# A change to a kernel

A Trainium2 kernel in raw Bass. Each change is traced through the code before it is run; then its result is given, and at the end why.

## The inputs

From the reference program:

~~~python
D_MODEL = 1024
BATCH = 1
SEQ = 512
DEPTH = 1
N_META = 16
HEAD_DIM = 64
SWA_Q_HEADS = D_MODEL // (2 * HEAD_DIM)
SWA_KV_HEADS = max(SWA_Q_HEADS // 4, 1)
SWA_GROUP = SWA_Q_HEADS // SWA_KV_HEADS
FOX_HEADS = D_MODEL // (2 * HEAD_DIM)
SWA_Q_W = SWA_Q_HEADS * HEAD_DIM
SWA_KV_W = SWA_KV_HEADS * HEAD_DIM
FOX_W = FOX_HEADS * HEAD_DIM
D_MIX = SWA_Q_W + FOX_W
OFF_QA = SWA_Q_W
OFF_KA = OFF_QA + SWA_KV_W
OFF_VA = OFF_KA + SWA_KV_W
OFF_QB = OFF_VA + FOX_W
OFF_KB = OFF_QB + FOX_W
OFF_VB = OFF_KB + FOX_W
D_PROJ = OFF_VB + FOX_HEADS
WINDOW = 128
BLOCK = 128
N_BUCKETS = 32
MAX_DISTANCE = 128
D_FF = -(-8 * D_MODEL // (3 * 256)) * 256
EPS = 1e-6
NEG_INF = -1e30
DEPTH_2 = 2
CONF_WIDTH = 512
CONF_KERNEL = 31
SC_WIDTH = 512
SC_KERNEL = 3
MLA_HEADS = 8
QK_NOPE = 64
QK_ROPE = 32
V_HEAD = 64
Q_LORA = 384
KV_LORA = 256
MLA_WIDTH = MLA_HEADS * V_HEAD
ROPE_THETA = 10000.0
Q_BLOCK = 128
N_BRANCH = 3
LN_EPS = 1e-5
RMS_EPS = 1e-6
ADA_SCALE = 0.5
def setup_inputs(seed=0):
    out = dict(first_inputs(seed))
    for name, value in second_inputs(seed + 1).items():
        if name != "x":
            out[name + "_2"] = value
    return out
def setup_inputs(seed=0):
    import zlib
    import numpy as np
    out = dict(_drawn_inputs(seed))
    spreads = {}
    factors = {'sinks': 8.0,
     'b_ada_2': 4.742,
     'conv_a_w_2': 3.335,
     'conv_a_b_2': 8.0,
     'ln_a_g_2': 8.0,
     'ln_a_b_2': 8.0,
     'w_a_out_2': 3.112,
     'q_norm_g_2': 8.0,
     'kv_norm_g_2': 8.0,
     'w_uq_2': 8.0,
     'w_ukv_2': 5.327,
     'w_c_out_2': 5.282}
    for name, (base, spread) in spreads.items():
        noise = np.random.default_rng([zlib.crc32(name.encode()), seed]).standard_normal(out[name].shape)
        drawn = base * np.exp(spread * noise) if base else spread * noise
        out[name] = __import__('jax').numpy.asarray(drawn.astype(out[name].dtype))
    for name, factor in factors.items():
        out[name] = (out[name] * factor).astype(out[name].dtype)
    return out
~~~

## The kernel

This version passes the check below. Parts that the changes do not touch are left out, as marked.

~~~python
import math
from contextlib import ExitStack
import numpy as np
import concourse.bass as bass
from concourse import mybir
ALU = mybir.AluOpType
ACT = mybir.ActivationFunctionType
AX = mybir.AxisListType
F32 = mybir.dt.float32
F32R = mybir.dt.float32r
I32 = mybir.dt.int32
P = 128
T = 512
NM = 16
D = 1024
KD = D // P
DH = 64
HEADS = 8
FF = 2816
KF = FF // P
NB = T // P
LAYERS = 2
CA, TAPS, CB = 512, 31, 3
KC = CA // P
BIG = 1e30
DEEPNORM_ALPHA = (2 * LAYERS) ** 0.25
MLA_SCALE = (64 + 32) ** -0.5
# ... lines 28 to 33 left out
S_IN, S_OUT, S_GU, S_DOWN = 0, 9, 13, 35
SLOTS1 = 46
# ... lines 36 to 38 left out
N_SLOTS = SLOTS1 + LAYERS * SLOTS2
ROW_W, ROW_M = 384, 272
ROW = ROW_W + ROW_M
V_BADA, V_CAW = 0, 24
V_CAB = V_CAW + KC * TAPS
V_LAG, V_LAB = V_CAB + KC, V_CAB + 2 * KC
# ... lines 45 to 51 left out
class Tally:
    def __init__(self, base=0):
        self.base, self.n = base, 0
    def add(self, k=1):
        self.n += k
    def val(self, extra=0):
        return self.base + (self.n + extra)
class Fills:
    def __init__(self, base0=0, base1=0):
        self.f = [Tally(base0), Tally(base1)]
    def take(self, b):
        self.f[b].add()
        return self.f[b].val()
class Chain:
    def __init__(self, eng, sem, base=0):
        self.eng, self.sem, self.base, self.n = eng, sem, base, 0
    def mark(self, ins):
        ins.then_inc(self.sem, 1)
        self.n += 1
        return self.n
    def need(self, mark):
# ... lines 73 to 86 stand in the diff
DENSE_STEPS = KD * (Q2_TILES + QA_TILES) + 4 * OF_TILES
FIRST_STEPS = 4
def dense_until(u):
    q2 = KD * Q2_TILES
# ... lines 91 to 99 left out
        return t, i % KD, KD, S_Q2 + t // 2, t % 2
    t = (i - n1) // 4
    return Q2_TILES + QA_TILES + t, (i - n1) % 4, 4, S_OF + t // 4, t % 4
def tiles_ended(u):
# ... lines 104 to 110 stand in the diff
        at = [base]
        def sb_at(name, shape, dt, offset):
            assert offset + 4 * int(np.prod(shape[1:])) <= nc.sbuf_usable_end // 32 * 32, name
            return nc.alloc_sbuf_tensor_at(name, shape, dt, offset=offset)
        def sb(name, shape, dt=F32, offset=None):
            if offset is not None:
                at[0] = offset
            t = sb_at(name, shape, dt, at[0])
            at[0] += (4 * int(np.prod(shape[1:])) + 31) // 32 * 32
            return t
        def sem(name):
            return ctx.enter_context(nc.semaphore(name))
        h = sb("h", [P, KD, T])
        o_xh = at[0]
        Xh = sb("Xh", [P, KD, T], F32R)
        o_xl = at[0]
        Xl = sb("Xl", [P, KD, T], F32R)
        Xf = sb_at("Xf", [P, KD, T], F32, o_xl)
# ... lines 129 to 132 left out
        ident = sb("ident", [P, P])
        ones = sb("ones", [P, P])
        mask = sb("mask", [P, NM + 384 + P])
        vec1 = sb("vec1", [P, 4 * KD])
        vec2 = sb("vec2", [P, LAYERS, NV2])
        ropec = sb("ropec", [P, 4])
        ada = sb("ada", [P, LAYERS * 24])
        eps = sb("eps", [P, 2])
        pos = sb_at("pos", [P, T], I32, at[0])
        rope_q = sb("rope_q", [P, T])
        o_sq = at[0]
        sq = sb("sq", [P, 2, T])
        acc = sb("acc", [P, T])
        R = sb("R", [P, T])
        tmp = sb("tmp", [P, 2, T])
        nmax = sb("nmax", [P, 4])
        rsum = sb("rsum", [P, 4])
# ... lines 150 to 155 stand in the diff
        Qa = sb("Qa", [P, 4, T])
        o_kb = at[0]
        Kb = sb("Kb", [P, HEADS, NM + T])
        Ka = sb("Ka", [P, NM + T])
        V = sb("V", [P, NB, 640])
        Vm = sb("Vm", [NM, 640])
        y1 = sb_at("y1", [P, KD, T], F32, o_qb)
        fox_h = [sb_at(f"fox_h{i}", [P, T], F32R, o_kb + 8 * (NM + T) * i) for i in range(4)]
        fox_l = [sb_at(f"fox_l{i}", [P, T], F32R, o_kb + 8 * (NM + T) * i + 4 * T) for i in range(4)]
        oh = [t[:, :] for t in fox_h] + [Xh[:, 4 + i, :] for i in range(4)]
        ol = [t[:, :] for t in fox_l] + [Xl[:, 4 + i, :] for i in range(4)]
# ... lines 167 to 205 left out
        act_h = sb("act_h", [P, 4, T], F32R)
        act_l = sb("act_l", [P, 4, T], F32R)
        ada_w = sb("ada_w", [P, 2, D])
        cact = sb("cact", [P, D])
        sgate = sb("sgate", [P, 2, T])
        ada_prod = sb("ada_prod", [P, D], offset=R0 + KF * 4 * T)
# ... lines 212 to 226 left out
        lat = sb("lat", [P, 5, T], offset=o_ain)
        lat_h = sb("lat_h", [P, 5, T], F32R, offset=o_pc)
        lat_l = sb("lat_l", [P, 5, T], F32R)
        krope = sb("krope", [P, 2, T])
# ... lines 231 to 247 left out
        ps = ctx.enter_context(nc.psum_tensor("ps", [P, 8 * T], F32))
        def bank(b, n=T, p0=0, p1=P, c0=0):
            return ps[p0:p1, b * T + c0:b * T + c0 + n]
        def vec(L, c):
            return vec2[:, bass.ds(L, 1), c]
        B_O, B_ST = 6, 7
# ... lines 254 to 260 left out
        w_lo_done = sem("w_lo_done")
        tile_full = sem("tile_full")
        slot_done = sem("slot_done")
        bank_read = [sem("bank_read0"), sem("bank_read1")]
# ... lines 265 to 270 stand in the diff
        lo_done = sem("lo_done")
        dve_own = sem("dve_own")
        act_own = sem("act_own")
        init_done = sem("init_done")
# ... lines 275 to 305 left out
        pt_done = sem("pt_done")
        pv_done = sem("pv_done")
        o_hi = sem("o_hi")
        o_lo = sem("o_lo")
# ... lines 310 to 316 stand in the diff
        ada_done = sem("ada_done")
        ada_copied = sem("ada_copied")
        pos_in = sem("pos_in")
        ang_done = sem("ang_done")
# ... lines 321 to 338 left out
        ln_out = sem("ln_out")
        h_scaled = sem("h_scaled")
        scratch = nc.dram_tensor("bias_scratch", (HEADS, P * ROW + ROW), F32, kind="Internal").ap()
        block = ctx.enter_context(nc.Block())
        N_CONST = 8
        @block.sync
        def _(sp):
            for i in range(4):
# ... lines 347 to 361 stand in the diff
        def _(pool):
            for dst, src in ((ident, "ident"), (mask, "mask"), (vec1, "vec1"), (vec2, "vec2"), (ropec, "ropec"),
                             (cum_tri, "cum_tri")):
                view = dst[:, :, :] if len(dst.shape) == 3 else dst[:, :]
                pool.dma_start(view, a[src]).then_inc(consts_in, 16)
            pool.dma_start(bfb[:, :], a["b_forget"].partition_broadcast(P)).then_inc(consts_in, 16)
            pool.dma_start(sinkb[:, :], a["sinks"].partition_broadcast(P)).then_inc(consts_in, 16)
            pool.dma_start(pos[:, :], a["positions"].partition_broadcast(P)).then_inc(pos_in, 16)
            def add_up(n, norm, tiles):
                if not (isinstance(norm, int) and norm == 0):
                    pool.wait_ge(consts_in, 16 * N_CONST)
                    pool.wait_ge(sum_full, norm)
                (first, s0, c0), (second, s1, c1) = tiles[:2]
                pool.wait_ge(s0, c0)
                pool.wait_ge(s1, c1)
                nc.gpsimd.tensor_tensor(acc[:, :], first, second, ALU.add).then_inc(sq_added, 2)
                for j, (src, ready, count) in enumerate(tiles[2:]):
                    pool.wait_ge(ready, count)
                    pool.wait_ge(sq_added, n + (j + 2))
                    nc.gpsimd.tensor_tensor(acc[:, :], acc[:, :], src, ALU.add).then_inc(sq_added, 1)
            def squares(k0, n, ready):
                return [(sq[:, (k0 + j) % 2, :], sq_ready, ready + (j + 1)) for j in range(n)]
            def add_squares(norm):
                add_up(KD * norm, norm, squares(0, KD, KD * norm))
# ... lines 386 to 391 left out
            def skew(dst, c0, n):
                src = scratch[:, c0:c0 + P * (ROW - 1)].rearrange("h (p r) -> p h r", r=ROW - 1)[:, :, 0:n]
                pool.dma_start(dst, src).then_inc(bias_in, 16)
            skew(bias0[:, :, 0:NM], ROW_W + P - 1 + P, NM)
            skew(bias0[:, :, NM:NM + P], P - 1 + P, P)
            skew(bias1[:, :, 0:NM], ROW_W + P - 1, NM)
            skew(bias1[:, :, NM:NM + 2 * P], P - 1, 2 * P)
            pool.wait_ge(cum_done, 2)
# ... lines 400 to 421 stand in the diff
                add_up(n, norm, squares(0, 3, nsq))
                add_up(n + 3, norm + 1, squares(1, 2, nsq + 3))
                pool.wait_ge(aug_in, 32)
                pool.wait_ge(kpe_both, L + 1)
                pool.wait_ge(sq_added, n + 5)
                pool.sem_inc(pool_step, 1)
                nc.gpsimd.tensor_copy(K[DH:P, :, :], krope[DH:P, 0:1, :].to_broadcast([DH, HEADS, T])
                                      ).then_inc(kpe_spread, 1)
                pool.wait_ge(kpe_spread, L + 1)
                add_up(n + 5, norm + 2, [(cacc[:, j, :], conv_done, KC * L + (j + 1)) for j in range(KC)])
                add_up(n + (5 + KC), norm + 3, squares(0, KC, nsq + 5))
# ... lines 433 to 437 left out
        def _(pe):
            def wait_fill(fills, b):
                v = fills.f[b].val()
                if not (isinstance(v, int) and v == 0):
                    pe.wait_ge(bank_read[b], v)
                fills.take(b)
            def mm3(o_, whi, wlo, xhi, xlo, start, stop):
                nc.tensor.matmul(o_, whi, xhi, start=start, stop=False)
                nc.tensor.matmul(o_, whi, xlo, start=False, stop=False)
                return nc.tensor.matmul(o_, wlo, xhi, start=False, stop=stop)
            def keep_busy(n, o_, cols=P):
                for _ in range(n):
                    nc.tensor.matmul(o_, ident[:, :], mask[:, 0:cols], start=True, stop=True)
            def w(g, c0, n=P):
                return w_hi[:, g % NBUF, c0:c0 + n], w_lo[:, g % NBUF, c0:c0 + n]
            def pair_tile(g, j, fills, xwait=None):
                wait_fill(fills, j)
                for k in range(KD):
                    if xwait is not None:
                        pe.wait_ge(*xwait(k))
                    whi, wlo = w(g, k * 2 * P + j * P)
                    last = mm3(bank(j), whi, wlo, Xh[:, k, :], Xl[:, k, :], k == 0, k == KD - 1)
                return last
            def meta_tile(g, j, b):
                for k in range(KD):
                    whi, wlo = w(g, k * 2 * P + j * P)
                    last = mm3(bank(b, NM), whi, wlo, Mh[:, k, :], Ml[:, k, :], k == 0, k == KD - 1)
                return last
            def pair_slot(g, fills, xwait=None):
                pe.wait_ge(w_lo_done, g + 1)
                for j in range(2):
                    last = pair_tile(g, j, fills, xwait if j == 0 else None)
                    last.then_inc(tile_full if j == 0 else slot_done, 1)
            def sums(norm, n_added):
                pe.wait_ge(sq_added, n_added)
                if not (isinstance(norm, int) and norm == 0):
                    pe.wait_ge(rt_done, norm)
                nc.tensor.matmul(bank(B_ST), ones[:, :], acc[:, :], start=True, stop=True).then_inc(sum_full, 1)
# ... lines 476 to 636 left out
            def dense(until):
                nonlocal done
                for i in range(done, until):
# ... lines 640 to 643 left out
                    if g < S_OF:
                        whi, wlo = w(g, k * 2 * P + j * P)
                        xh, xl = Xh[:, k, :], Xl[:, k, :]
                    else:
                        if tile == Q2_TILES + QA_TILES:
                            pe.wait_ge(o_lo, k + 1)
                        whi, wlo = w(g, k * T + j * P)
# ... lines 651 to 658 left out
            for b in range(2):
                pe.wait_ge(bank_read[b], fills.f[b].val())
# ... lines 661 to 670 left out
            for g in range(S_OW, S_GU):
                pe.wait_ge(w_lo_done, g + 1)
                for j in range(4):
                    wait_fill(fills, j % 2)
                    for k in range(4):
                        if g == S_OW and j == 0:
                            pe.wait_ge(o_lo, 4 + k + 1)
# ... lines 678 to 723 stand in the diff
                for s in range(2):
                    g = G + (L_UQ + s)
                    pe.wait_ge(w_lo_done, g + 1)
                    if s == 0:
                        pe.wait_ge(lo_done, split0 + (KD + 3))
                    for j in range(4):
                        wait_fill(fills, j % 2)
                        for k in range(3):
                            whi, wlo = w(g, k * 4 * P + j * P)
                            last = mm3(bank(j % 2), whi, wlo, lat_h[:, k, :], lat_l[:, k, :], k == 0, k == 2)
                        last.then_inc(slot_done if j == 3 else tile_full, 1)
                g = G + L_UKV
                pe.wait_ge(w_lo_done, g + 1)
                pe.wait_ge(lo_done, split0 + (KD + 5))
                for j in range(4):
                    wait_fill(fills, j % 2)
                    for k in range(2):
                        whi, wlo = w(g, k * 4 * P + j * P)
                        last = mm3(bank(j % 2), whi, wlo, lat_h[:, 3 + k, :], lat_l[:, 3 + k, :], k == 0, k == 1)
                    last.then_inc(tile_full, 1)
                for t in range(NB):
                    wait_fill(fills, t % 2)
                    for k in range(2):
                        whi, wlo = w(g, D + k * T, T)
# ... lines 748 to 785 left out
                def y_slot(s, yh, yl, ready):
                    pe.wait_ge(w_lo_done, G + (s + 1))
                    for j in range(4):
                        wait_fill(fills, j % 2)
                        for k in range(KC):
                            if j == 0:
                                pe.wait_ge(lo_done, split0 + (ready - KC + 1 + k))
                            whi, wlo = w(G + s, k * 4 * P + j * P)
                            last = mm3(bank(j % 2), whi, wlo, yh[:, k, :], yl[:, k, :], k == 0, k == KC - 1)
                        last.then_inc(slot_done if j == 3 else tile_full, 1)
# ... lines 796 to 801 left out
                for s in range(4):
                    pair_slot(G + (L_M + 12 + s), fills)
                    if s < 2:
                        sums(nsum + (2 + s), nadd + (5 + KC * (s + 1)))
                for s in range(2):
                    y_slot(L_M + 16 + s, ya_h, ya_l, KD + 5 + 3 * KC)
                for s in range(4):
                    pair_slot(G + (L_WO + s), fills,
                              xwait=(lambda k: (lo_done, split0 + (KD + 5 + 3 * KC + k + 1))) if s == 0 else None)
                sums(nsum + 4, nadd + (5 + 2 * KC + KD))
                sums(nsum + 5, nadd + (5 + 2 * KC + 2 * KD))
                assert fills.f[0].n == FILL2 and fills.f[1].n == FILL2, (fills.f[0].n, fills.f[1].n)
        @block.scalar
        def _(sc):
# ... lines 816 to 822 stand in the diff
                    sc.wait_ge(slot_done, g - NBUF + 1)
                c = slice(0, SLOT) if part is None else slice(part * SLOT // 4, (part + 1) * SLOT // 4)
                last = act_(w_hi[:, g % NBUF, c], w_raw[:, g % NBUF, c], ACT.Copy)
                last.then_inc(w_hi_done, 4 if part is None else 1)
            def square(src, n, k, width=D):
                if not (isinstance(n, int) and n < 2):
                    sc.wait_ge(sq_added, n - 1)
                act_(sq[:, k % 2, :], src, ACT.Square, scale=width ** -0.5).then_inc(sq_ready, 1)
            def root(norm, e=0):
                sc.wait_ge(sum_full, norm + 1)
                act_(R[:, :], bank(B_ST), ACT.Sqrt, bias=eps[:, e:e + 1]).then_inc(rt_done, 1)
            def hi(dst, n, k, src=None):
                sc.wait_ge(t_ready, n + 1)
                act_(dst, tmp[:, k % 2, :] if src is None else src, ACT.Copy).then_inc(hi_done, 1)
            def full(tf, g, last):
                if last:
                    sc.wait_ge(slot_done, g + 1)
                else:
                    tf.add()
                    sc.wait_ge(tile_full, tf.val())
# ... lines 843 to 919 left out
            def exp_unit(u):
# ... lines 921 to 923 left out
                c0 = (3 + 2 * (u % 2)) * T - (NM if not swa and b == 3 else 0)
# ... lines 925 to 943 left out
            def out_hi(i):
# ... lines 945 to 947 left out
                act_(oh[i], bank(B_O + i % 2), ACT.Copy).then_inc(o_hi, 1)
            def dense_read(t):
# ... lines 950 to 954 left out
                elif t < Q2_TILES + QA_TILES:
                    act_(Qa[:, t - Q2_TILES, :], bank(t % 2), ACT.Copy, scale=-0.125).then_inc(bank_read[t % 2], 1)
                else:
                    act_(y1[:, t - Q2_TILES - QA_TILES, :], bank(t % 2), ACT.Copy).then_inc(bank_read[t % 2], 1)
            sc.wait_ge(aug_in, 32)
            exp_unit(0)
            for u in range(UNITS):
# ... lines 962 to 965 left out
                    dense_read(t)
                if u in SPLITS:
                    slot_hi(*SPLITS[u])
# ... lines 969 to 998 stand in the diff
                    sc.wait_ge(slot_done, q + (S_DOWN - 1))
                for kk in range(2):
                    act_(act_h[:, 2 * (q % 2) + kk, :], act[:, 2 * q + kk, :], ACT.Copy).then_inc(ah_done, 1)
# ... lines 1002 to 1021 stand in the diff
                split0 = SP1 + SP2 * L
                nsum = NORM1 + NORM2 * L
                nadd = SQ1 + SQ2 * L
# ... lines 1025 to 1038 stand in the diff
                sc.wait_ge(kpe_done, L + 1)
                act_(krope[96:P, 0, :], krope[64:96, 0, :], ACT.Copy).then_inc(kpe_both, 1)
                next_hi(L_CG + 1)
                for j in range(2):
                    full(tf, G + L_CG, j == 1)
                    act_(cg[:, j, :], bank(j), ACT.Silu).then_inc(bank_read[j], 1)
                root(nsum + 1)
                for j in range(3, 5):
                    hi(lat_h[:, j, :], split0 + (KD + j), KD + j)
                next_hi(L_CG + 2)
                for j in range(2):
                    full(tf, G + (L_CG + 1), j == 1)
                    act_(cg[:, 2 + j, :], bank(j), ACT.Silu).then_inc(bank_read[j], 1)
# ... lines 1052 to 1055 left out
                for j in range(4):
                    full(tf, G + L_UKV, False)
                    for e in range(2):
                        last = act_(K[0:DH, 2 * j + e, :], bank(j % 2, T, DH * e, DH * (e + 1)), ACT.Copy,
                                    scale=-MLA_SCALE)
# ... lines 1061 to 1076 left out
                for hd in range(HEADS):
                    if hd < 6:
                        next_hi(L_A + hd + 1)
                    for b in range(NB):
                        n = P * (b + 1)
                        sc.wait_ge(max2_done, U0 + (NB * hd + b + 1))
                        act_(Pc[:, P * tri(b):P * tri(b) + n], bank(2 + b, n), ACT.Exp, scale=-1.0,
                             bias=nmax[:, b:b + 1], accum_out=rsum[:, b:b + 1]).then_inc(exp2_done, 1)
# ... lines 1085 to 1118 left out
                for s in range(4):
# ... lines 1120 to 1124 left out
                    if s == 1:
                        root(nsum + 3, 1)
                        for t in range(KC):
                            sc.wait_ge(ln_mid, (KC + KD) * L + (t + 1))
                            act_(cacc[:, t, :], cacc[:, t, :], ACT.Silu, scale=vec(L, V_LAG + t),
                                 bias=vec(L, V_LAB + t)).then_inc(ya_act, 1)
# ... lines 1131 to 1133 left out
                for s in range(2):
                    next_hi(L_M + 17 + s)
                    tf.add(3)
                    for j in range(4 * s, 4 * s + 4):
                        sc.wait_ge(t_ready, split0 + (KD + 17 + j + 1))
                        act_(Xh[:, j, :], m[:, j, :], ACT.Copy).then_inc(hi_done, 1)
# ... lines 1140 to 1146 left out
                for j in range(KD):
                    sc.wait_ge(ln_mid, (KC + KD) * L + (KC + j + 1))
                    act_(h[:, j, :], h[:, j, :], ACT.Identity, scale=vec(L, V_LG + j), bias=vec(L, V_LB + j)
                         ).then_inc(ln_out, 1)
                assert tf.n == TF2, tf.n
        @block.vector
        def _(ve):
            own = Chain(ve, dve_own)
            def tt(o_, a_, b_, op):
                return nc.vector.tensor_tensor(o_, a_, b_, op)
            def ts(o_, a_, s1, s2, op0, op1=None):
                return nc.vector.tensor_scalar(o_, a_, s1, s2, op0, op1) if op1 is not None else \
                    nc.vector.tensor_scalar(o_, a_, s1, s2, op0)
# ... lines 1160 to 1166 stand in the diff
                last = tt(w_lo[:, g % NBUF, c], w_raw[:, g % NBUF, c], w_hi[:, g % NBUF, c], ALU.subtract)
                if part in (None, 3):
                    last.then_inc(w_lo_done, 1)
            def rest(n, k, xh, xl, src=None):
                ve.wait_ge(hi_done, n + 1)
                tt(xl, tmp[:, k % 2, :] if src is None else src, xh, ALU.subtract).then_inc(lo_done, 1)
            def split(items, n0, k0):
                for i, (pre, _, _) in enumerate(items):
                    if not (isinstance(n0, int) and n0 + i < 2):
                        ve.wait_ge(lo_done, n0 + (i - 1))
                    pre(tmp[:, (k0 + i) % 2, :]).then_inc(t_ready, 1)
# ... lines 1178 to 1180 left out
            def split_input(pre, n0):
                for j in range(KD):
                    pre(Xf[:, j, :], j).then_inc(t_ready, 1)
                    if j:
                        rest(n0 + (j - 1), 0, Xh[:, j - 1, :], Xl[:, j - 1, :], src=Xf[:, j - 1, :])
                rest(n0 + (KD - 1), 0, Xh[:, KD - 1, :], Xl[:, KD - 1, :], src=Xf[:, KD - 1, :])
            def inv_root(norm):
                ve.wait_ge(rt_done, norm + 1)
                own.link(nc.vector.reciprocal(R[:, :], R[:, :]))
            def full(tf, g, last):
                if last:
                    ve.wait_ge(slot_done, g + 1)
                else:
                    tf.add()
                    ve.wait_ge(tile_full, tf.val())
# ... lines 1196 to 1276 left out
            def max_unit(u):
# ... lines 1278 to 1287 left out
                c0 = (3 + 2 * (u % 2)) * T - (NM if u < UNITS // 2 and b == 3 else 0)
# ... lines 1289 to 1291 left out
            def norm_unit(u):
# ... lines 1293 to 1299 left out
                ts(Pr[:, u % 3, 0:n], Pr[:, u % 3, 0:n], rinv[:, k:k + 1], None, ALU.mult).then_inc(p_done, 1)
            def out_lo(i):
                ve.wait_ge(o_hi, i + 1)
                tt(ol[i], bank(B_O + i % 2), oh[i], ALU.subtract).then_inc(o_lo, 1)
            max_unit(0)
            for u in range(UNITS):
# ... lines 1306 to 1309 left out
                if u + 1 < UNITS:
                    max_unit(u + 1)
                if u in SPLITS:
                    slot_lo(*SPLITS[u])
# ... lines 1314 to 1357 stand in the diff
                    r = 2 * (q % 2) + kk
# ... lines 1359 to 1379 stand in the diff
                own = Chain(ve, dve_own, OWN1 + OWN2 * L)
                tf = Tally(TF1 + TF2 * L)
                G = SLOTS1 + SLOTS2 * L
                split0 = SP1 + SP2 * L
                nsum = NORM1 + NORM2 * L
                bf = Fills(FILL1[0] + FILL2 * L, FILL1[1] + FILL2 * L)
                def next_lo(s):
# ... lines 1387 to 1400 stand in the diff
                own.link(tt(krope[64:96, 0, :], krope[64:96, 0, :], krope[64:96, 1, :], ALU.add))
                ts(krope[64:96, 0, :], krope[64:96, 0, :], -MLA_SCALE, None, ALU.mult).then_inc(kpe_done, 1)
                def latents(norm, j0, j1, g0):
                    inv_root(norm)
                    split([((lambda o_, j=j: stt(o_, lat[:, j, :], vec(L, g0 + j - j0), R[:, :], ALU.mult, ALU.mult)),
                            lat_h[:, j, :], lat_l[:, j, :]) for j in range(j0, j1)], split0 + (KD + j0), KD + j0)
                latents(nsum, 0, 3, V_QG)
                next_lo(L_CG + 1)
                latents(nsum + 1, 3, 5, V_KG)
                next_lo(L_CG + 2)
# ... lines 1411 to 1413 left out
                for s in range(2):
                    next_lo(L_UQ + s + 1)
                    for j in range(4):
                        full(tf, G + (L_UQ + s), j == 3)
                        tt(Q[:, 4 * s + j, :], bank(j % 2), rope_q[:, :], ALU.mult).then_inc(bank_read[j % 2], 1)
# ... lines 1419 to 1726 left out
~~~

## The check

Each version is built for the chip and then run in the instruction-level simulator with its race detector on. The run must end, and the outputs must be finite and agree with the reference within bounds. A version can fail by a data race, a semaphore race, a deadlock, NaN or inf, wrong values, a read of memory that it has not written, or a refusal by the build. The simulator fills memory that was never written with NaN and refuses most reads of bytes that still belong to an earlier tile. The race detector takes semaphore waits and drains, with what follows from them, as order. Queue order serves between TensorE's matmuls and transposes, except in the row-tile case below; on another engine it does not order a compute instruction's write after an earlier compute instruction's read, whatever the distance. It also counts as data races, when nothing orders them, two engines on one PSUM bank and 32-partition quadrant, reads included; two matmuls from different row tiles of one tiling mode into one bank and quadrant; and two Pool instructions in which different Q7 cores both read or both write the same 16 partitions, the cores being counted from each operand's start partition. A wait on an engine's compute instruction covers its earlier compute instructions. Most reads of SBUF or PSUM bytes last written under another tensor's name are refused, padding included.

## Change 1, to the kernel above

~~~diff
--- before.py
+++ after.py
@@ -73,14 +73,14 @@
         self.eng.wait_ge(self.sem, self.base + mark)
     def link(self, ins):
         self.need(self.mark(ins))
-TF1, TF2 = 3 + NB + 1 + 3 + 6 + 6 + KF, 66
+TF1, TF2 = 3 + NB + 1 + 3 + 6 + 6 + KF + KD - 1, 66
 FILL1 = (5 + 3 + 4 + 4 + KF + 1, 4 + 3 + 4 + 4 + KF + 1)
 FILL2 = 55
 SQ1, SQ2 = 4 * KD, 5 + 2 * KC + 2 * KD
 SQUARES2 = 5 + KC + KD
 NORM1, NORM2 = 4, 6
 SP1, SP2 = 2 * KD, KD + 5 + 3 * KC + KD
-OWN1, OWN2 = 134, 177
+OWN1, OWN2 = 164, 177
 UNITS = 2 * HEADS * NB
 S_Q2, S_QA, S_OF, S_OW = 6, 7, 9, 11
 Q2_TILES, QA_TILES, OF_TILES = 2, 4, 8
@@ -104,7 +104,7 @@
     return [dense_step(i)[0] for i in range(dense_until(u - 1), dense_until(u))
             if dense_step(i)[1] == dense_step(i)[2] - 1]
 SPLITS = {u0 + 2 * k: (g, k) for u0, g in ((1, 7), (9, 8), (18, 9), (31, 10), (44, 11), (55, 12)) for k in range(4)}
-def program(nc, a, out, block1_only=False):
+def program(nc, a, out):
     ctx = ExitStack()
     with ctx:
         base = (nc.sbuf_base + 31) // 32 * 32
@@ -150,6 +150,9 @@
         rinv = sb("rinv", [P, 4])
         esink = sb("esink", [P, 4])
         ada_sum = sb("ada_sum", [P, 2])
+        rs = sb("rs", [P, NB])
+        ri = sb("ri", [P, NB])
+        warm = sb("warm", [P, 1])
         R0 = at[0]
         o_qb = at[0]
         Qb = sb("Qb", [P, HEADS, T])
@@ -265,6 +268,9 @@
         sq_ready = sem("sq_ready")
         sq_added = sem("sq_added")
         sum_full = sem("sum_full")
+        diag_done = sem("diag_done")
+        r_spread = sem("r_spread")
+        sgate_done = sem("sgate_done")
         rt_done = sem("rt_done")
         t_ready = sem("t_ready")
         hi_done = sem("hi_done")
@@ -310,7 +316,6 @@
         ah_done = sem("ah_done")
         al_done = sem("al_done")
         down_read = sem("down_read")
-        h_done = sem("h_done")
         adaw_in = [sem("adaw_in0"), sem("adaw_in1")]
         c_in = sem("c_in")
         cact_done = sem("cact_done")
@@ -347,15 +352,11 @@
                 sp.dma_start(h[:, 2 * i:2 * i + 2, :], a["xT"][:, 2 * i:2 * i + 2, :]).then_inc(x_in[i], 16)
             def load(g):
                 sp.dma_start(w_raw[:, g % NBUF, :], a["w"][g, :, :]).then_inc(w_landed[g % NBUF], 16)
-            n_slots = SLOTS1 if block1_only else N_SLOTS
-            for g in range(n_slots):
+            for g in range(N_SLOTS):
                 if g >= NBUF:
                     sp.wait_ge(slot_done, g - NBUF + 1)
                 load(g)
-            if block1_only:
-                sp.wait_ge(h_done, 2 * KD)
-            else:
-                sp.wait_ge(ln_out, LAYERS * KD)
+            sp.wait_ge(ln_out, LAYERS * KD)
             sp.dma_start(out, h[:, :, :]).then_inc(out_done, 16)
             sp.wait_ge(out_done, 16)
         @block.gpsimd
@@ -400,22 +401,22 @@
             pool.wait_ge(rows_out, 1)
             pool.dma_start(Kb[64:65, :, :], cum[:, :]).then_inc(aug_in, 16)
             pool.dma_start(Qb[65:66, :, :], ncum[:, NM:NM + T]).then_inc(aug_in, 16)
-            if not block1_only:
-                pool.wait_ge(slot_done, S_OW + 1)
-                pool.dma_start(cact[:, :], a["c"].partition_broadcast(P)).then_inc(c_in, 16)
-                def load_ada(t):
-                    pool.dma_start(ada_w[:, t % 2, :], a["w_ada"][t, :, :]).then_inc(adaw_in[t % 2], 16)
-                for t in range(2):
-                    load_ada(t)
-            add_squares(1)
+            pool.wait_ge(slot_done, S_OW + 1)
+            pool.dma_start(cact[:, :], a["c"].partition_broadcast(P)).then_inc(c_in, 16)
+            def load_ada(t):
+                pool.dma_start(ada_w[:, t % 2, :], a["w_ada"][t, :, :]).then_inc(adaw_in[t % 2], 16)
+            for t in range(2):
+                load_ada(t)
+            def add_early_squares(norm, late):
+                add_up(KD * norm, norm, squares(0, KD - late, KD * norm))
+                pool.wait_ge(sum_full, norm + 1)
+                pool.sem_inc(sq_added, late)
+            add_early_squares(1, 1)
             add_squares(2)
-            if not block1_only:
-                for t in range(2, LAYERS * 24):
-                    pool.wait_ge(ada_done, t)
-                    load_ada(t)
-            add_squares(3)
-            if block1_only:
-                return
+            for t in range(2, LAYERS * 24):
+                pool.wait_ge(ada_done, t)
+                load_ada(t)
+            add_early_squares(3, 2)
             for L in range(LAYERS):
                 n, norm = SQ1 + SQ2 * L, NORM1 + NORM2 * L
                 nsq = SQ1 + SQUARES2 * L
@@ -678,46 +679,100 @@
                         whi, wlo = w(g, k * T + j * P)
                         last = mm3(bank(j % 2), whi, wlo, oh[4 + k], ol[4 + k], k == 0, k == 3)
                     last.then_inc(slot_done if j == 3 else tile_full, 1)
-            keep_busy(4, bank(B_O), T)
-            sums(1, 2 * KD)
-            keep_busy(10, bank(B_O), T)
+            def token_sums(norm, n_added, late, b):
+                pe.wait_ge(sq_added, n_added)
+                pe.wait_ge(rt_done, norm)
+                for t in range(NB):
+                    nc.tensor.matmul(bank(b, 1, c0=t), acc[:, t * P:(t + 1) * P], ones[:, 0:1], start=t == 0, stop=False)
+                for i in late:
+                    pe.wait_ge(sq_ready, KD * norm + i + 1)
+                    for t in range(NB):
+                        last = nc.tensor.matmul(bank(b, 1, c0=t), sq[:, i % 2, t * P:(t + 1) * P], ones[:, 0:1],
+                                                start=False, stop=i == KD - 1 and t == NB - 1)
+                last.then_inc(sum_full, 1)
+            def spread(n, b):
+                pe.wait_ge(diag_done, n)
+                for t in range(NB):
+                    last = nc.tensor.matmul(bank(b, P, c0=P * t), ones[:, :], tmp[:, 1, t * P:(t + 1) * P],
+                                            start=True, stop=True)
+                last.then_inc(r_spread, 1)
+            def two_slots(g, ready):
+                pe.wait_ge(w_lo_done, g + 2)
+                for k in range(KD):
+                    pe.wait_ge(lo_done, ready + k + 1)
+                    for i in range(4):
+                        whi, wlo = w(g + i // 2, k * 2 * P + i % 2 * P)
+                        last = mm3(bank(i), whi, wlo, Xh[:, k, :], Xl[:, k, :], k == 0, k == KD - 1)
+                        if k == KD - 1:
+                            last.then_inc(tile_full if i % 2 == 0 else slot_done, 1)
+            token_sums(1, 2 * KD - 1, (KD - 1,), B_ST)
+            keep_busy(1, bank(B_O), T)
+            spread(1, 5)
+            keep_busy(3, bank(B_O), T)
+            for b in range(2):
+                wait_fill(fills, b)
+            two_slots(S_GU, KD)
             sums(2, 3 * KD)
-            keep_busy(10, bank(B_O), T)
-            for k in range(KD):
-                pe.wait_ge(lo_done, KD + k + 1)
-            for g in range(S_GU, S_DOWN):
-                pair_slot(g, fills)
+            for b in range(2):
+                fills.f[b].add(1)
+            for g in range(S_GU + 2, S_DOWN):
+                pe.wait_ge(w_lo_done, g + 1)
+                for j in range(2):
+                    pe.wait_ge(bank_read[j], fills.f[j].val(-1))
+                    fills.take(j)
+                    for k in range(KD):
+                        whi, wlo = w(g, k * 2 * P + j * P)
+                        last = mm3(bank(2 * ((g - S_GU) % 2) + j), whi, wlo, Xh[:, k, :], Xl[:, k, :],
+                                   k == 0, k == KD - 1)
+                    last.then_inc(tile_full if j == 0 else slot_done, 1)
             for b in range(2):
                 wait_fill(fills, b)
             def down_slot(q):
                 g = S_DOWN + q
                 pe.wait_ge(w_lo_done, g + 1)
-                for kk in range(2):
-                    pe.wait_ge(al_done, 2 * q + kk + 1)
+                def product(kk, j):
                     r = 2 * (q % 2) + kk
+                    whi, wlo = w(g, kk * D + j * P)
+                    return mm3(bank(j), whi, wlo, act_h[:, r, :], act_l[:, r, :],
+                               q == 0 and kk == 0, q == KF // 2 - 1 and kk == 1)
+                if q < KF // 2 - 1:
+                    for kk in range(2):
+                        pe.wait_ge(al_done, 2 * q + kk + 1)
+                        for j in range(KD):
+                            last = product(kk, j)
+                    last.then_inc(slot_done, 1)
+                else:
+                    pe.wait_ge(al_done, 2 * q + 2)
                     for j in range(KD):
-                        whi, wlo = w(g, kk * D + j * P)
-                        last = mm3(bank(j), whi, wlo, act_h[:, r, :], act_l[:, r, :],
-                                   q == 0 and kk == 0, q == KF // 2 - 1 and kk == 1)
-                last.then_inc(slot_done, 1)
+                        product(0, j)
+                        product(1, j).then_inc(tile_full if j < KD - 1 else slot_done, 1)
             pe.wait_ge(rt_done, 3)
             for q in range(KF // 2):
                 down_slot(q)
+            pe.wait_ge(down_read, 3)
+            token_sums(3, 4 * KD - 2, (KD - 2, KD - 1), 4)
             pe.wait_ge(down_read, KD - 2)
-            sums(3, 4 * KD)
+            keep_busy(1, bank(B_O), T)
+            spread(2, 5)
+            keep_busy(3, bank(B_O), T)
             assert (fills.f[0].n, fills.f[1].n) == FILL1, (fills.f[0].n, fills.f[1].n)
-            if block1_only:
-                return
             for L in range(LAYERS):
                 fills = Fills(FILL1[0] + FILL2 * L, FILL1[1] + FILL2 * L)
                 G = SLOTS1 + SLOTS2 * L
                 nsum = NORM1 + NORM2 * L
                 nadd = SQ1 + SQ2 * L
                 split0 = SP1 + SP2 * L
-                for s in range(3):
-                    pair_slot(G + s, fills, xwait=(lambda k: (lo_done, split0 + (k + 1))) if s == 0 else None)
-                    if s == 1:
-                        sums(nsum, nadd + 3)
+                for b in range(2):
+                    wait_fill(fills, b)
+                two_slots(G, split0)
+                sums(nsum, nadd + 3)
+                pe.wait_ge(w_lo_done, G + 3)
+                for j in range(2):
+                    fills.f[j].add(2)
+                    for k in range(KD):
+                        whi, wlo = w(G + 2, k * 2 * P + j * P)
+                        last = mm3(bank(4 + j), whi, wlo, Xh[:, k, :], Xl[:, k, :], k == 0, k == KD - 1)
+                    last.then_inc(tile_full if j == 0 else slot_done, 1)
                 pair_slot(G + L_CG, fills)
                 sums(nsum + 1, nadd + 5)
                 pair_slot(G + (L_CG + 1), fills)
@@ -816,7 +871,7 @@
             def act_(o_, i_, f, **kw):
                 return nc.scalar.activation(o_, i_, f, **kw)
             def slot_hi(g, part=None):
-                if g >= (SLOTS1 if block1_only else N_SLOTS):
+                if g >= N_SLOTS:
                     return
                 sc.wait_ge(w_landed[g % NBUF], 16 * (g // NBUF + 1))
                 if g >= NBUF:
@@ -969,30 +1024,37 @@
                 if u % (2 * NB) == 1 and u > 1:
                     out_hi(u // (2 * NB) - 1)
             out_hi(7)
+            def token_root(norm, b):
+                sc.wait_ge(sum_full, norm + 1)
+                act_(rs[:, :], bank(b, NB), ACT.Sqrt, bias=eps[:, 0:1]).then_inc(rt_done, 1)
+            act_(warm[:, :], eps[:, 0:1], ACT.Sqrt)
             for s in range(S_OW, S_GU):
-                if s == S_OW:
-                    slot_hi(S_GU)
                 for j in range(4):
                     full(tf, s, j == 3)
                     n = 4 * (s - S_OW) + j
                     sc.wait_ge(bank_read[j % 2], FILL1[j % 2] - KF - 4 + n // 2)
                     square(y1[:, n, :], KD + n, n)
-            root(1)
+                    if n == 2:
+                        slot_hi(S_GU)
+                    if n == KD - 2:
+                        slot_hi(S_GU + 1)
+            token_root(1, B_ST)
             for j in range(KD):
-                sc.wait_ge(h_done, j + 1)
+                sc.wait_ge(t_ready, KD + j + 1)
+                act_(Xh[:, j, :], h[:, j, :], ACT.Identity, scale=vec1[:, 2 * KD + j:2 * KD + j + 1]
+                     ).then_inc(hi_done, 1)
                 square(h[:, j, :], 2 * KD + j, j)
+            slot_hi(S_GU + 2)
             root(2)
-            for j in range(KD):
-                hi(Xh[:, j, :], KD + j, j, Xf[:, j, :])
-            if not block1_only:
-                sc.wait_ge(c_in, 16)
-                act_(cact[:, :], cact[:, :], ACT.Silu).then_inc(cact_done, 1)
+            sc.wait_ge(c_in, 16)
+            act_(cact[:, :], cact[:, :], ACT.Silu).then_inc(cact_done, 1)
             f0, f1 = FILL1[0] - KF, FILL1[1] - KF
             for t in range(KF):
-                slot_hi(S_GU + t + 1)
-                sc.wait_ge(tile_full, tf.val(1 + t))
+                if t:
+                    slot_hi(S_GU + t + 2)
+                sc.wait_ge(bank_read[0], f0 + t)
                 sc.wait_ge(bank_read[1], f1 - 2 + t)
-                act_(sgate[:, t % 2, :], bank(0), ACT.Silu).then_inc(bank_read[0], 1)
+                act_(sgate[:, t % 2, :], tmp[:, t % 2, :], ACT.Silu).then_inc(sgate_done, 1)
             tf.add(KF)
             def down_hi(q):
                 if q >= 2:
@@ -1002,20 +1064,16 @@
             sc.wait_ge(bank_read[1], FILL1[1] - 1)
             for q in range(KF // 2):
                 if q:
-                    slot_hi(S_DOWN + q)
+                    slot_hi(S_DOWN + q + 1)
                 down_hi(q)
-            if not block1_only:
-                slot_hi(SLOTS1)
-            sc.wait_ge(slot_done, SLOTS1)
-            if not block1_only:
-                sc.wait_ge(ada_done, 2 * KF + 1)
+            act_(warm[:, :], eps[:, 0:1], ACT.Sqrt)
             for j in range(KD):
+                full(tf, SLOTS1 - 1, j == KD - 1)
                 square(bank(j), 3 * KD + j, j)
-                act_(y[:, j, :], bank(j), ACT.Copy).then_inc(bank_read[j] if j < 2 else down_read, 1)
-            root(3)
+                if j == KD - 2:
+                    slot_hi(SLOTS1 + 1)
+            token_root(3, 4)
             assert tf.n == TF1, tf.n
-            if block1_only:
-                return
             for L in range(LAYERS):
                 G = SLOTS1 + SLOTS2 * L
                 tf = Tally(TF1 + TF2 * L)
@@ -1025,14 +1083,17 @@
                 b1 = FILL1[1] + FILL2 * L
                 def next_hi(s):
                     slot_hi(G + s)
+                if L:
+                    next_hi(1)
                 for j in range(KD):
                     hi(Xh[:, j, :], split0 + j, j, Xf[:, j, :])
+                next_hi(2)
                 for k in range(5):
-                    if k % 2 == 0:
-                        next_hi(k // 2 + 1)
+                    if k == 4:
+                        next_hi(3)
                     full(tf, G + k // 2, k % 2 == 1)
-                    square(bank(k % 2), nadd + k, k, 3 * P if k < 3 else 2 * P)
-                    act_(lat[:, k, :], bank(k % 2), ACT.Copy).then_inc(bank_read[k % 2], 1)
+                    square(bank(k), nadd + k, k, 3 * P if k < 3 else 2 * P)
+                    act_(lat[:, k, :], bank(k), ACT.Copy).then_inc(bank_read[k % 2], 1)
                 root(nsum)
                 for j in range(3):
                     hi(lat_h[:, j, :], split0 + (KD + j), KD + j)
@@ -1160,7 +1221,7 @@
             def stt(o_, a_, s_, b_, op0, op1):
                 return nc.vector.scalar_tensor_tensor(o_, a_, s_, b_, op0, op1)
             def slot_lo(g, part=None):
-                if g >= (SLOTS1 if block1_only else N_SLOTS):
+                if g >= N_SLOTS:
                     return
                 ve.wait_ge(w_hi_done, 4 * g + (4 if part is None else part + 1))
                 c = slice(0, SLOT) if part is None else slice(part * SLOT // 4, (part + 1) * SLOT // 4)
@@ -1314,44 +1375,56 @@
                 if u % (2 * NB) == 3 and u > 3:
                     out_lo(u // (2 * NB) - 1)
             out_lo(7)
-            tf.n = TF1 - KF - (S_GU - S_OW) * 3
+            tf.n = TF1 - (KD - 1) - KF - (S_GU - S_OW) * 3
             for s in range(S_OW, S_GU):
-                if s == S_OW:
-                    slot_lo(S_GU)
                 for j in range(4):
                     full(tf, s, j == 3)
                     n = 4 * (s - S_OW) + j
                     tt(y1[:, n, :], bank(j % 2), y1[:, n, :], ALU.add).then_inc(bank_read[j % 2], 1)
-            def add_norm(norm, g0, y):
-                inv_root(norm)
-                for j in range(KD):
-                    own.link(stt(tmp[:, j % 2, :], y[:, j, :], vec1[:, g0 + j:g0 + j + 1], R[:, :],
-                                 ALU.mult, ALU.mult))
-                    tt(h[:, j, :], h[:, j, :], tmp[:, j % 2, :], ALU.add).then_inc(h_done, 1)
-            add_norm(1, KD, y1)
+                    if n == 2:
+                        slot_lo(S_GU)
+            slot_lo(S_GU + 1)
+            def token_roots(norm, n):
+                ve.wait_ge(rt_done, norm + 1)
+                own.link(nc.vector.reciprocal(ri[:, :], rs[:, :]))
+                for t in range(NB):
+                    last = ts(tmp[:, 1, t * P:(t + 1) * P], ident[:, :], ri[:, t:t + 1], None, ALU.mult)
+                last.then_inc(diag_done, 1)
+                ve.wait_ge(r_spread, n)
+            def raw_rest(j):
+                ve.wait_ge(hi_done, KD + j + 1)
+                stt(Xl[:, j, :], h[:, j, :], vec1[:, 2 * KD + j:2 * KD + j + 1], Xh[:, j, :], ALU.mult, ALU.subtract
+                    ).then_inc(lo_done, 1)
+            token_roots(1, 1)
+            for j in range(KD):
+                own.link(stt(tmp[:, j % 2, :], y1[:, j, :], vec1[:, KD + j:KD + j + 1], bank(5), ALU.mult, ALU.mult))
+                tt(h[:, j, :], h[:, j, :], tmp[:, j % 2, :], ALU.add).then_inc(t_ready, 1)
+                if j:
+                    raw_rest(j - 1)
+            raw_rest(KD - 1)
+            slot_lo(S_GU + 2)
             inv_root(2)
-            split_input(lambda o_, j: stt(o_, h[:, j, :], vec1[:, 2 * KD + j:2 * KD + j + 1], R[:, :],
-                                          ALU.mult, ALU.mult), KD)
-            if not block1_only:
-                ve.wait_ge(cact_done, 1)
+            ve.wait_ge(cact_done, 1)
             def ada_column(t, half, par, prod):
                 ve.wait_ge(adaw_in[par], 16 * half + 16)
                 ve.wait_ge(ada_done, t + 1)
                 nc.vector.tensor_tensor_reduce(prod, ada_w[:, par, :], cact[:, :], 1.0, 0.0, ALU.mult, ALU.add,
                                                ada_sum[:, par:par + 1]).then_inc(ada_done, 1)
                 ve.wait_ge(ada_done, t + 2)
-                nc.vector.tensor_copy(ada[:, t:t + 1] if isinstance(t, int) else ada[:, bass.ds(t, 1)],
-                                      ada_sum[:, par:par + 1]).then_inc(ada_copied, 1)
+                nc.vector.tensor_copy(ada[:, t:t + 1], ada_sum[:, par:par + 1]).then_inc(ada_copied, 1)
             f0, f1 = FILL1[0] - KF, FILL1[1] - KF
             for t in range(KF):
-                slot_lo(S_GU + t + 1)
-                ve.wait_ge(bank_read[0], f0 + t)
+                full(tf, S_GU + t, False)
+                b = 2 * (t % 2)
+                tt(tmp[:, t % 2, :], bank(b), R[:, :], ALU.mult).then_inc(bank_read[0], 1)
+                if t:
+                    slot_lo(S_GU + t + 2)
+                ve.wait_ge(sgate_done, t + 1)
+                own.link(tt(sgate[:, t % 2, :], sgate[:, t % 2, :], R[:, :], ALU.mult))
                 ve.wait_ge(slot_done, S_GU + t + 1)
-                tt(act[:, t, :], sgate[:, t % 2, :], bank(1), ALU.mult).then_inc(bank_read[1], 1)
-                if not block1_only:
-                    for c in (2 * t, 2 * t + 1):
-                        ada_column(c, c // 2, c % 2, ada_prod[:, :])
-            tf.add(KF)
+                tt(act[:, t, :], sgate[:, t % 2, :], bank(b + 1), ALU.mult).then_inc(bank_read[1], 1)
+                for c in (2 * t, 2 * t + 1):
+                    ada_column(c, c // 2, c % 2, ada_prod[:, :])
             def down_lo(q):
                 for kk in range(2):
                     ve.wait_ge(ah_done, 2 * q + kk + 1)
@@ -1359,21 +1432,30 @@
                     tt(act_l[:, r, :], act[:, 2 * q + kk, :], act_h[:, r, :], ALU.subtract).then_inc(al_done, 1)
             for q in range(KF // 2):
                 if q:
-                    slot_lo(S_DOWN + q)
+                    slot_lo(S_DOWN + q + 1)
                 down_lo(q)
-            if not block1_only:
-                slot_lo(SLOTS1)
-            if not block1_only:
-                for t in range(2 * KF, 24 * LAYERS):
-                    ada_column(t, t // 2, t % 2, sgate[:, :, :].rearrange("p a n -> p (a n)"))
-                ve.wait_ge(ada_copied, 24 * LAYERS)
-                for l in range(LAYERS):
-                    own.link(tt(ada[:, 24 * l:24 * l + 24], ada[:, 24 * l:24 * l + 24], vec2[:, l, V_BADA:V_BADA + 24],
-                                ALU.add))
-                    own.link(ts(ada[:, 24 * l + 8:24 * l + 16], ada[:, 24 * l + 8:24 * l + 16], 1.0, None, ALU.add))
-            add_norm(3, 3 * KD, y)
-            if block1_only:
-                return
+            for t in range(2 * KF, 24 * LAYERS):
+                ada_column(t, t // 2, t % 2, sgate[:, :, :].rearrange("p a n -> p (a n)"))
+            ve.wait_ge(ada_copied, 24 * LAYERS)
+            for l in range(LAYERS):
+                own.link(tt(ada[:, 24 * l:24 * l + 24], ada[:, 24 * l:24 * l + 24], vec2[:, l, V_BADA:V_BADA + 24],
+                            ALU.add))
+                own.link(ts(ada[:, 24 * l + 8:24 * l + 16], ada[:, 24 * l + 8:24 * l + 16], 1.0, None, ALU.add))
+            tf.add(KD - 1)
+            for j in range(KD):
+                ve.wait_ge(sq_ready, 3 * KD + j + 1)
+                ts(y[:, j, :], bank(j), vec1[:, 3 * KD + j:3 * KD + j + 1], None, ALU.mult
+                   ).then_inc(bank_read[j] if j < 2 else down_read, 1)
+            slot_lo(SLOTS1 + 1)
+            ve.wait_ge(down_read, KD - 2)
+            token_roots(3, 2)
+            for j in range(KD):
+                own.link(tt(tmp[:, j % 2, :], y[:, j, :], bank(5), ALU.mult))
+                own.link(tt(h[:, j, :], h[:, j, :], tmp[:, j % 2, :], ALU.add))
+                ts(Xf[:, j, :], h[:, j, :], ada[:, 8 + j:9 + j], ada[:, j:j + 1], ALU.mult, ALU.add).then_inc(t_ready, 1)
+                if j:
+                    rest(SP1 + j - 1, 0, Xh[:, j - 1, :], Xl[:, j - 1, :], src=Xf[:, j - 1, :])
+            rest(SP1 + KD - 1, 0, Xh[:, KD - 1, :], Xl[:, KD - 1, :], src=Xf[:, KD - 1, :])
             assert own.n == OWN1, ('own1', own.n)
             assert tf.n == TF1, tf.n
             for L in range(LAYERS):
@@ -1387,14 +1469,15 @@
                     slot_lo(G + s)
                 def ada_col(c):
                     return ada[:, bass.ds(24 * L + c, 1)]
-                ve.wait_ge(h_done, 2 * KD)
-                split_input(lambda o_, j: ts(o_, h[:, j, :], ada_col(8 + j), ada_col(j), ALU.mult, ALU.add), split0)
-                for s in range(3):
+                if L:
+                    next_lo(1)
+                    split_input(lambda o_, j: ts(o_, h[:, j, :], ada_col(8 + j), ada_col(j), ALU.mult, ALU.add), split0)
+                for s in range(1, 3):
                     next_lo(s + 1)
                 tf.add(3)
                 ve.wait_ge(slot_done, G + 3)
-                tt(krope[64:96, 0, :], bank(1, T, 64, 96), rope_q[64:96, :], ALU.mult)
-                tt(krope[64:96, 1, :], bank(1, T, 96, P), rope_q[96:P, :], ALU.mult).then_inc(bank_read[1], 1)
+                tt(krope[64:96, 0, :], bank(5, T, 64, 96), rope_q[64:96, :], ALU.mult)
+                tt(krope[64:96, 1, :], bank(5, T, 96, P), rope_q[96:P, :], ALU.mult).then_inc(bank_read[1], 1)
                 bf.f[0].add(3)
                 bf.f[1].add(3)
                 ve.wait_ge(bank_read[1], bf.f[1].val())
~~~

### Trace

1. The diff, in order.
 - Constants: TF1 gains KD-1 = 7 and OWN1 goes from 134 to 164.
 - `block1_only` goes from every queue.
 - SBUF: `rs`, `ri`, `warm` are added before R0.
 - Semaphores: `diag_done`, `r_spread`, `sgate_done` are added and `h_done` is removed.
 - Pool: `add_early_squares(1, 1)` and `(3, 2)`.
 - PE: `token_sums`, `spread`, `two_slots`; gate/up on banks 0..3; the last down slot is ordered by j; layer slots G..G+2 use banks 0..5.
 - Scalar: `token_root`, raw Xh copies, sgate from tmp, squares of down banks, lat from bank k.
 - Vector: `token_roots`, `raw_rest`, gate/up scaled by R, y from banks 0..7, and the layer 0 split moved before the loop.

2. Space. `rs`, `ri` and `warm` take 32 bytes each after padding, so R0 moves by 96 bytes. The total cannot be formed, since the regions after R0 are partly left out. Growth is small.

3. Does `sq_added` reach the right counts? For norm 1, `add_up(8, 1, squares(0, 7, 8))` adds 2 and then 5, giving 15. `token_sums(1, 2*KD-1, (7,), B_ST)` waits for 15, then for `sq_ready` 8+7+1 = 16, and reads `sq[:, 1, :]`. Its last matmul raises `sum_full` to 2. Pool waits for `sum_full` 2 and adds 1, giving 16. `square(h, 16, 0)` waits for `sq_added` 15 and writes sq slot 0, whose last reader was tile 6, added at 15. `square(h, 17, 1)` waits for 16, which follows the PE read of slot 1. The next `add_up(16, 2)` waits for `sum_full` 2, so acc is free. Norm 3: six tiles give 24+6 = 30, and PE waits for 30 and then `sq_ready` 31 and 32. Scalar square 30 waits for 29 (tile 28 added, slot 0) and square 31 waits for 30 (tile 29, slot 1). Pool then adds 2, giving 32 = 4*KD. This closes.

4. Accumulation flags in `token_sums`. Column 0 of bank b has start=True, clearing bits for the bank on all quadrants, since M = 128. Columns 1..3 have start=False on clear bits, so they overwrite. Late tiles accumulate on set bits. The PSUM page of the Trainium skill gives this idiom: `first_mm` only on the first matmul issued there, with disjoint columns. acc and ones are F32, and the old `sums` used both. Only the last matmul has stop=True, and on hardware `last_mm` has no effect. Closed.

5. `spread` computes ones.T @ diag(ri), giving ri by token on all rows, in four 128-column pieces of bank 5. Each has start=True, which clears bits but keeps data, and nothing accumulates there. `token_roots` writes tmp slot 1 under `diag_done`; PE waits for it. The first loop trip writes tmp slot 0, and trip 1 writes slot 1 after `ve.wait_ge(r_spread, n)`. Closed.
 For ri, `own.link` waits on the reciprocal before the `ts` reads it. The next `rs` write by scalar at norm 3 follows much later waits.

6. Banks 4 to 7 at the first norm. Bank 5 must be free of attention-unit readers before `spread(1, 5)`. PE waits for `diag_done` 1 from vector, after `token_roots` behind its completed unit work. Scalar's unit reads precede its `rt_done` increment, which vector waits for, so they are covered. B_O is 6: `keep_busy(1, bank(B_O), T)` follows `token_sums`, whose wait on `sq_ready` 16 covers scalar's earlier out_hi reads. Vector's out_lo reads end before `o_lo` 8, which PE waited for in the S_OW loop (`4 + k + 1` up to 8). Closed.

7. `two_slots(S_GU, KD)` writes banks 0..3. Banks 0 and 1 have `wait_fill`. Banks 2 and 3 held unit scores and transposes, covered by step 6's waits. It waits for `lo_done` 8+k+1. Increments: tile_full for i = 0, 2 and slot_done for i = 1, 3. At k = 7 the order is bank 0 tile_full, bank 1 slot_done S_GU+1, bank 2 tile_full, bank 3 slot_done. Readers expect this order. Closed.

8. Does the scalar/vector exchange over raw X hold? Vector trip j: stt to tmp, own.link, then h += tmp with t_ready to KD+j+1. Scalar waits for 9+j, writes Xh with scale vec1, raises hi_done, and squares h. `raw_rest(j)` waits for `hi_done` KD+j+1 and writes Xl. Xh and Xl slots 4..7 are also oh and ol, read by the S_OW matmuls. Those ended before `sq_ready` 16, so they are ordered through scalar's slot_done reads. tmp slot j%2 is rewritten at trip j+2 after the add of trip j: the own.link at j+1 waits on a later vector instruction, which covers it. h read by `raw_rest` is only rewritten at the down norm.
 Bank 5 is PE-written only later, at `spread(2, 5)`, and y products into bank 5 of the down phase come after `bank_read` waits.

9. The scale. X raw is h*g without R, and R is per token, so gate = R*bank and up = R*bank. `tmp = bank(b)*R`, then silu into sgate, then sgate*R*bank(b+1). The algebra holds. `inv_root(2)` waits for `rt_done` 3; own.link guards R. `root(2)` writes R while the previous R readers, far earlier, are ordered.

10. Gate/up counts. Let FILL1[0] = F0, with f0 = F0-22. Vector at t raises bank_read[0] to f0+t+1 or f0+t, depending on the base. FILL1 = (5+3+4+4+22+1, ...): the fills include KF and one final wait_fill. At the end bank_read[0] must reach F0-1 before the last `wait_fill`, since `wait_fill` waits for the present n and then takes. So before gate t = 0, bank_read[0] = F0-1-22 = f0-1, and after trip t it is f0+t. Scalar waits for `bank_read[0]` f0+t, meaning trip t's tmp is written. Correct. `bank_read[1]` f1-2+t: after trip t it is f1+t, so f1-2+t means trip t-2 read its sgate slot. Correct.
 tmp slot t%2 is rewritten by vector at t+2 after `sgate_done` t+1 was waited on at t. Closed.
 PE: `wait_fill` takes one, add(1) takes the second, so n = f0+1. For g = S_GU+2, it waits for n-1 = f0, meaning trip 0 has read bank 0. Correct. At g = S_GU+3, n = f0+2, wait f0+1. Correct. At the last, n = f0+KF = F0 less the final take: before the loop n was f0-1, so two slots give f0+1, 20 more give f0+21, and `wait_fill` takes F0. It waits for F0-1 = f0+21, the last trip. Matches the assertion.

11. `sums(2, 3*KD)` writes B_ST after `rt_done` 2, i.e. `token_root` read bank 7. Placing it after two_slots cannot hang: w_hi for S_GU+1 is issued at n = 6, and lo at the end of the S_OW loop. Slot S_GU+2: scalar's `slot_hi(S_GU+2)` needs w_landed, and `sp` needs `slot_done`, with NBUF left out. For S_GU+2 the landed buffer depends on slot_done g-NBUF+1. In scalar this precedes `root(2)`. If NBUF were 2 it would need slot_done S_GU+1, raised by two_slots at k = 7, which depends on Xl 7 from vector, not on scalar's later work. `slot_hi(S_GU+1)` at n = 6 would need slot_done S_GU, raised by the S_OW stage's last matmul, at j = 3, whose PE wait is bank_read for n = 5, satisfied. No hang for two buffers.
 Middle trips: `slot_hi(S_GU+t+2)` at t comes before scalar's wait on bank_read[0]; it needs slot_done S_GU+t+1, PE's slot t, independent. At t = 21 it prepares S_GU+23 = S_DOWN+1, needing slot_done S_GU+22, the last gate/up slot, which precedes this. In vector `slot_lo(S_GU+t+2)` follows tmp, and scalar issued hi before. Closed. Down: q prepares S_DOWN+q+1, from q = 1 to 10, ending S_DOWN+11 = SLOTS1. It needs slot_done S_DOWN+q, i.e. slot q-1, which needs al_done 2q, from trip q-1. Closed.

12. Down end. y product j raises tile_full for j<7 and slot_done for j = 7. Scalar squares bank j after `full`; vector waits for sq_ready and reads bank j: ordered, no collision. y scaled by vec1 while squares use the unscaled bank: correct. `slot_hi(SLOTS1+1)` after square 30 needs slot_done SLOTS1, all products done. PE then waits down_read 3 (banks 2, 3, 4) and writes bank 4; scalar squares other banks. down_read 3 does not need square 30's blocked successor: Pool's adds for these squares wait on PE only for `sum_full` 3, which `sums(2, 3*KD)` raised before. Square 31 waits for sq_added 30, independent. Then down_read 6 covers banks up to 7, so banks 5 and 6 are free for spread and keep_busy. Closed.
 `warm` reads eps and writes alone on scalar twice; same-engine rewrite of `warm`, with the many waits between them, is ordered by semaphores in a cycle with vector.

13. sgate in `ada_column` for t≥44 as prod: scalar's sgate reads have ended and vector owns it; ada_done waits chain writes. The first prod write follows vector's own reads of sgate, with ada_done waits following the increments. Bank_read waits on down stages cover it too. The y buffer against act_h, act_l or ada_prod lies in omitted lines; the old y had the same place relative to R0 but scalar wrote it after `sc.wait_ge(ada_done, 2*KF+1)`. Now vector writes y after its own ada work and ada_copied 48, so any ada_prod overlap is ordered.

14. Layer stage. Layer 0 split: h linked, Xf written, t_ready to SP1+j+1 where SP1 = 16: prior t_ready 16. Xf shares Xl's bytes under o_xl; `rest` reads Xf and writes Xl. Previously last written under Xl: vector overwrites, then reads as Xf: same name. PE's Xl reads ended before slot_done S_DOWN. Scalar writes Xh. Ordered. Banks 0..3 of two_slots: `wait_fill` covers 0 and 1; 2, 3 via down_read 6. Bank 4, written by slot G+2, was read by `token_root(3, 4)`: ordered through `rt_done` 4 to diag_done 2, which `spread` waited for. Bank 5 was read by vector for all j before lo_done SP1+8. For L = 1 banks 4 and 5 follow earlier waits from layer 0. lat read order k = 0..4 in banks 0..4; krope from bank 5; PE's `sums(nsum)` requires squares 0..2, issued after two_slots. Counts: `wait_fill` takes 1, add(2) gives 3, and readers increment bank_read[0] for k = 0, 2, 4 and bank_read[1] for k = 1, 3, then krope, 3 each. Correct. CG `pair_slot` waits for all three.
 In layer 1, can Xh writes still precede wait? `split_input` remains; order of `slot_hi(1)` before `hi` for L = 1 matches `next_lo(1)` before the split. `next_hi(2)` after 8 hi's: needs, with two buffers, slot_done G+1, independent.
 Layer 1's h reads: the removed h_done wait was a constant reached in block 1; ln_out waits lie in omitted lines.

15. OWN1: +30. New own links: token_roots 1 each replaces inv_root's 1; norm 1: 8 as before; gate/up 22; norm 3: 16 against 8. Total +30, giving 164. TF1: vector's tf.n start TF1-7-22-6, then 6, 22 and 7. Scalar likewise: tf.add(22), 7 by full. Correct.

16. Forecast. Every count and bank handover worked out closes. The riskiest new access is the PE write of bank 4 in `token_sums(3, ...)` while scalar and vector still read other down banks; `pe.wait_ge(down_read, 3)` closes it. Residual doubt sits in the left-out lines, NBUF and layer 1 handovers among them. The version is expected to pass.

Verdict before the run: it passes the check (chance of passing: 73 in 100).

### Result

The version passed the check. It also gave the right result on a Trainium2 chip.

## Why change 1 passed

A near version failed with a data race:

~~~text
PsumBankConflict: PSUM bank conflict (core 0): DVE READ(ps) and the earlier Activation READ(ps) both use PSUM bank 0, partitions 0-31, and nothing orders them: the earlier instruction is Activation instruction #460 and engine DVE is only synchronized with Activation instructions through #458.
Prior Instruction I-10339 : ACT Activation wait:S[sq_added]>=23 out=[dt.float32@sq_66_set:[[1024, 128], [1, 512]]] in=[dt.float32@ps_set:[[4096, 128], [1, 512]], 0, 0.03125, 0] func=ActivationFunctionType.Square  update:S[sq_ready]++1
[cut]
~~~

From that version to this one:

~~~diff
--- before.py
+++ after.py
@@ -750,6 +750,7 @@
             for q in range(KF // 2):
                 down_slot(q)
+            pe.wait_ge(down_read, 3)
+            token_sums(3, 4 * KD - 2, (KD - 2, KD - 1), 4)
             pe.wait_ge(down_read, KD - 2)
-            token_sums(3, 4 * KD - 2, (KD - 2, KD - 1), 4)
             keep_busy(1, bank(B_O), T)
             spread(2, 5)
@@ -1441,6 +1442,7 @@
                             ALU.add))
                 own.link(ts(ada[:, 24 * l + 8:24 * l + 16], ada[:, 24 * l + 8:24 * l + 16], 1.0, None, ALU.add))
+            tf.add(KD - 1)
             for j in range(KD):
-                full(tf, SLOTS1 - 1, j == KD - 1)
+                ve.wait_ge(sq_ready, 3 * KD + j + 1)
                 ts(y[:, j, :], bank(j), vec1[:, 3 * KD + j:3 * KD + j + 1], None, ALU.mult
                    ).then_inc(bank_read[j] if j < 2 else down_read, 1)
~~~

The easiest break is in norm 3, where two engines read the same down-projection bank. Scalar runs `square(bank(j), 3 * KD + j, j)` and Vector runs `ts(y[:, j, :], bank(j), ...)`. The check counts reads by two engines of one bank and quadrant as a race when nothing orders them, and the Trainium skill's PSUM page reports a hardware error for ScalarE-read with VectorE-read.

The line that keeps it right is `ve.wait_ge(sq_ready, 3 * KD + j + 1)`. For j = 0 it waits for 25, which only the square of bank 0 can raise, since 24 squares came before.

The near version had `full(tf, SLOTS1 - 1, j == KD - 1)` there. That let both engines start on the same matmul completion. Its message names a DVE read and an Activation Square of bank 0 that waits `sq_added>=23`, which is square 24, j = 0. `tf.add(KD - 1)` keeps the tile count that `full` used to advance.

Vector's count then carries both engines' reads. `pe.wait_ge(down_read, 3)` means banks 2, 3 and 4 are squared and read, so `token_sums(3, ...)` may write bank 4. That earlier placement is the near diff's other hunk, which the message does not concern.

The trace in hindsight. The forecast was right. Step 12 decided it: "vector waits for sq_ready and reads bank j: ordered, no collision" is the order the near version lacked.

Step 13 is false in "scalar's sgate reads have ended": scalar writes `sgate` and reads `tmp`; vector had waited `sgate_done` up to 22.

Step 16 put the riskiest access at PE's write of bank 4; the near run shows the shared read of bank 0 as the demonstrated risk, already closed by step 12.

The slot handovers of steps 11, 12 and 14 supposed two buffers. The kernel before the change rules that out: Vector ran `slot_lo(S_GU)` before the bank reads that slot S_OW needed to end, which would hang with two. With more buffers the waits ask for less, so the finding of no hang stands. Layer 1's banks 4 and 5 and the `ln_out` waits in step 14 rested on left-out lines. The pass settles these doubts for the check, and the correct result on the chip agrees.

To carry over. When a change makes two engines read one PSUM bank, check that the second reader waits on the first reader's own completion, not merely on the matmul that filled the bank.
